# A change to a kernel

A Trainium2 kernel in Tile. Each change is traced through the code before it is run; then its result is given, and at the end why.

## The inputs

From the reference program:

~~~python
D_MODEL = 1024
BATCH = 1
SEQ = 512
DEPTH = 1
PLE_DIM = 256
RET_HEADS = 4
RET_QK_DIM = 256
RET_V_DIM = 512
RET_CHUNK = 128
MLA_HEADS = 8
MLA_NOPE_DIM = 128
MLA_ROPE_DIM = 64
MLA_QK_DIM = MLA_NOPE_DIM + MLA_ROPE_DIM
MLA_V_DIM = 128
MLA_Q_LORA = 384
MLA_KV_LORA = 256
ATTN_BLOCK = 128
D_FF = 4 * D_MODEL
ROPE_BASE = 10000.0
RMS_EPS = 1e-6
RET_QK_W = RET_HEADS * RET_QK_DIM
RET_V_W = RET_HEADS * RET_V_DIM
MLA_V_W = MLA_HEADS * MLA_V_DIM
IN_SIZES = (RET_QK_W, RET_QK_W, RET_V_W, RET_V_W, MLA_Q_LORA, MLA_KV_LORA, MLA_ROPE_DIM, D_MODEL, D_MODEL)
IN_WIDTH = sum(IN_SIZES)
kernel_name = "hybrid_retention_mla_gated_block"
_drawn_inputs = setup_inputs
def setup_inputs(seed: int = 0) -> dict:
    key = jax.random.key(seed)
    ks = jax.random.split(key, 24)
    def dense(k, shape, fan_in):
        return jax.random.normal(k, shape, jnp.float32) * (fan_in ** -0.5)
    def gain(k, n):
        return 1.0 + 0.05 * jax.random.normal(k, (DEPTH, n), jnp.float32)
    x = jax.random.normal(ks[0], (BATCH, SEQ, D_MODEL), jnp.float32)
    p = jax.random.normal(ks[1], (DEPTH, BATCH, SEQ, PLE_DIM), jnp.float32)
    offset = jax.random.randint(ks[2], (BATCH, 1), 0, 1024, dtype=jnp.int32)
    positions = offset + jnp.arange(SEQ, dtype=jnp.int32)[None, :]
    return {
        "x": x,
        "p": p,
        "positions": positions,
        "norm_mix": gain(ks[3], D_MODEL),
        "w_in": dense(ks[4], (DEPTH, D_MODEL, IN_WIDTH), D_MODEL),
        "ret_norm": gain(ks[5], RET_V_W),
        "q_lat_norm": gain(ks[6], MLA_Q_LORA),
        "kv_lat_norm": gain(ks[7], MLA_KV_LORA),
        "w_uq": dense(ks[8], (DEPTH, MLA_Q_LORA, MLA_HEADS * MLA_QK_DIM), MLA_Q_LORA),
        "w_ukv": dense(ks[9], (DEPTH, MLA_KV_LORA, MLA_HEADS * (MLA_NOPE_DIM + MLA_V_DIM)), MLA_KV_LORA),
        "q_norm": gain(ks[10], MLA_QK_DIM),
        "k_norm": gain(ks[11], MLA_QK_DIM),
        "w_br": dense(ks[12], (DEPTH, RET_V_W, D_MODEL), RET_V_W),
        "w_bm": dense(ks[13], (DEPTH, MLA_V_W, D_MODEL), MLA_V_W),
        "w_o": dense(ks[14], (DEPTH, D_MODEL, D_MODEL), D_MODEL),
        "norm_mlp": gain(ks[15], D_MODEL),
        "w_up": dense(ks[16], (DEPTH, D_MODEL, D_FF), D_MODEL),
        "w_down": dense(ks[17], (DEPTH, D_FF, D_MODEL), D_FF),
        "norm_ple": gain(ks[18], D_MODEL),
        "w_ple_gate": dense(ks[19], (DEPTH, D_MODEL, D_MODEL), D_MODEL),
        "w_ple": dense(ks[20], (DEPTH, PLE_DIM, D_MODEL), PLE_DIM),
    }
def setup_inputs(seed=0):
    import zlib
    import numpy as np
    out = dict(_drawn_inputs(seed))
    spreads = {}
    factors = {'ret_norm': 14.997,
     'q_lat_norm': 8.0,
     'kv_lat_norm': 8.0,
     'q_norm': 8.0,
     'k_norm': 8.0,
     'norm_ple': 61.116,
     'norm_mlp': 3.755}
    for name, (base, spread) in spreads.items():
        noise = np.random.default_rng([zlib.crc32(name.encode()), seed]).standard_normal(out[name].shape)
        drawn = base * np.exp(spread * noise) if base else spread * noise
        out[name] = __import__('jax').numpy.asarray(drawn.astype(out[name].dtype))
    for name, factor in factors.items():
        out[name] = (out[name] * factor).astype(out[name].dtype)
    return out
~~~

## The kernel

This version passes the check below. Parts that the changes do not touch are left out, as marked.

~~~python
from contextlib import ExitStack
import numpy as np
import concourse.bass as bass
import concourse.tile as tile
from concourse import mybir
from concourse._compat import with_exitstack
F32 = mybir.dt.float32
F32R = mybir.dt.float32r
I32 = mybir.dt.int32
AF = mybir.ActivationFunctionType
ALU = mybir.AluOpType
AX = mybir.AxisListType
P = 128
S = 512
D = 1024
RH, RQK, RV = 4, 256, 512
MH, NOPE, ROPE, VD = 8, 128, 64, 128
QL, KVL = 384, 256
QKD = NOPE + ROPE
DFF = 4096
EPS = 1e-6
O_RQ, O_RK, O_RV, O_RG, O_CQ, O_CKV, O_KR, O_GR, O_GM = 0, 1024, 2048, 4096, 6144, 6528, 6784, 6848, 7872
G_MIX, G_RET, G_QL, G_KVL, G_QN, G_QA, G_QB, G_KN, G_KR, G_MLP, G_PLE, G_N = (
    0, 8, 24, 27, 29, 30, 31, 32, 33, 34, 42, 50)
C_ID, C_MASK, C_IND, C_INVR, C_INVM, C_SGN, C_N = 0, 128, 256, 260, 261, 262, 263
NDYN, NKEEP, NW, NRAW, NDRAW, AHEAD, PREP, EARLY, PAD = 45, 16, 3, 6, 4, 1, 3, 1, 104
GROUPS = DFF // 1024
def _tiles(w, rows, cols):
    m = w[rows][:, cols]
    nk = m.shape[0] // P
    return m.reshape(nk, P, m.shape[1]).transpose(1, 0, 2).reshape(P, nk * m.shape[1])
def _rng(a, n):
    return np.arange(a, a + n)
def chunk_specs():
    spec = {}
    def add(key, name, rows, cols):
        spec[key] = (len(rows) // P * len(cols), lambda w: _tiles(w[name], rows, cols))
# ... lines 38 to 61 left out
        for key, name in (("bm", "w_bm"), ("o", "w_o"), ("pg", "w_ple_gate")):
            add((key, n), name, full, _rng(n * P, P))
    for h in range(RH):
        for key, o in (("rq", O_RQ), ("rk", O_RK)):
# ... lines 66 to 73 left out
    for kb in range(2):
        for fb in range(2):
            for q in range(RH // 2):
                for c in range(2):
                    add(("w", ("rv", q), kb, fb, c), "w_in", _rng(kb * S + c * 2 * P, 2 * P), _rng(O_RV + (2 * q + fb) * RV, RV))
            for h in range(RH):
                add(("w", ("rg", h), kb, fb, 0), "w_in", _rng(kb * S, S), _rng(O_RG + h * RV + fb * 256, 256))
    for gg in range(GROUPS):
# ... lines 82 to 90 left out
def constants():
# ... lines 92 to 97 left out
    c[:, C_INVM] = np.tile(10000.0 ** (-np.arange(32, dtype=np.float64) / 32), 4)
    c[64:96, C_SGN] = -1.0
    c[96:128, C_SGN] = 1.0
    log_g = np.log1p(-np.exp2(-5.0 - np.arange(RH)))
    diff = (np.arange(640) - 128)[None, :] - np.arange(P)[:, None]
    dec = np.where(diff >= 0, np.exp(np.maximum(diff, 0)[None] * log_g[:, None, None]), 0.0) * RQK ** -0.5
    return c, dec.astype(np.float32)
@with_exitstack
def trunk_layer(ctx: ExitStack, tc: tile.TileContext, xT, pT, pos, gains, const, decay, wstream, outT):
    nc = tc.nc
    cpool = ctx.enter_context(tc.tile_pool(name="cpool", bufs=1))
    small = ctx.enter_context(tc.tile_pool(name="small", bufs=3))
    small.tile([P, PAD], F32, tag="pad", name="pad", bufs=1)
    wpool = ctx.enter_context(tc.tile_pool(name="wpool", bufs=NW))
    keep = ctx.enter_context(tc.tile_pool(name="keep", bufs=NKEEP))
    spill = ctx.enter_context(tc.tile_pool(name="spill", bufs=1, space=bass.MemoryType.DRAM))
    head = ctx.enter_context(ExitStack())
    hpool = head.enter_context(tc.tile_pool(name="hpool", bufs=1))
    dyn = head.enter_context(tc.tile_pool(name="dyn", bufs=NDYN))
    psum = head.enter_context(tc.tile_pool(name="psum", bufs=8, space=bass.MemoryType.PSUM))
    tail = ctx.enter_context(ExitStack())
    hpool.tile([P, 128], F32, tag="pad", name="hpad")
    TT, STT, TS = nc.vector.tensor_tensor, nc.vector.scalar_tensor_tensor, nc.vector.tensor_scalar
    ACT = nc.scalar.activation
    def MM(*a, **k):
        return tc.keep_in_program_order(nc.tensor.matmul(*a, **k))
    def T(name, dtype=F32):
        return dyn.tile([P, S], dtype, tag="t", name=name)
    def K(name, dtype=F32):
        return keep.tile([P, S], dtype, tag="k", name=name)
    def B(name):
        return psum.tile([P, S], F32, tag="ps", name=name)
    def sm(name, m=4, keep=False):
        return small.tile([P, m], F32, tag=name if keep else f"s_{name}", name=name, bufs=1 if keep else 2)
    cst = cpool.tile([P, C_N], F32, tag="cst", name="cst")
    gn = cpool.tile([P, G_N], F32, tag="gn", name="gn")
    ones = cpool.tile([P, 32], F32, tag="ones", name="ones")
    maskr = hpool.tile([P, 3 * P], F32R, tag="maskr", name="maskr")
    identr = hpool.tile([P, P], F32R, tag="identr", name="identr")
    ath = hpool.tile([P, 1408], F32R, tag="ath", name="ath")
    atl = hpool.tile([P, 1408], F32R, tag="atl", name="atl")
    ident = cst[:, C_ID:C_ID + P]
    def g(col):
        return gn[:, col:col + 1]
    def at(j):
        o, n = ((640, 512), (256, 384), (1152, 256), (0, 256))[j]
        return ath[:, o:o + n], atl[:, o:o + n]
    spec = chunk_specs()
    offset, o = {}, 0
    for key, (width, _) in spec.items():
        offset[key] = o
        o += P * width
    steps, wt = [], {}
    def step(key, fn, *args):
        steps.append((key, fn, args))
    def chunk(key):
        width, o = spec[key][0], offset[key]
        fetched.add(key)
        return wstream[o:o + P * width].rearrange("(p c) -> p c", p=P)
    dw, fetched = {}, set()
    def prepare(key):
        if key[0] == "sw":
            _, blk, p, c = key
            def more(raw, kb, fb):
                nc.gpsimd.dma_start(raw, chunk(("w", blk, kb, fb, c)), accum_op=ALU.add)
            if p in (6, 4):
                return more(dw[blk, "t", c], *((0, 0) if p == 6 else (1, 0)))
            kb, fb = {1: (0, 0), 7: (0, 1), 2: (1, 0), 5: (0, 1), 3: (1, 1)}[p]
            nm = f"{blk[0]}{blk[1]}{p}{c}"
            if p == 7 and blk[0] == "dn":
                raw = tail_pool["w"].tile([P, 1024], F32, tag="draw", name="dr_" + nm, bufs=NDRAW)
            else:
                raw = wpool.tile([P, 1024], F32, tag="wraw", name="wr_" + nm, bufs=NRAW)
            nc.sync.dma_start(raw, chunk(("w", blk, kb, fb, c)))
            dw[blk, "t" if p == 7 else p, c] = raw
            if p == 7:
                more(raw, 1, 1)
            elif p == 5:
                more(raw, 0, 0)
            return
        width = spec[key][0]
        nm = "_".join(str(x) for x in key)
        raw = wpool.tile([P, width], F32, tag="wraw", name="wr_" + nm, padded_shape=[P, 1024], bufs=NRAW)
        nc.sync.dma_start(raw, chunk(key))
        dw[key] = raw
    def load_chunk(key):
        sign = 1.0
        if key[0] == "sw":
            _, blk, p, c = key
            raw = dw[blk, "t" if p in (7, 6, 4) else p, c]
            nm = f"{blk[0]}{blk[1]}{p}{c}"
            if p in (1, 4) and blk[0] != "dn":
                sign = -1.0
        else:
            raw = dw[key]
            nm = "_".join(str(x) for x in key)
        width = raw.shape[-1]
        hi = wpool.tile([P, width], F32R, tag="whi", name="wh_" + nm, padded_shape=[P, 1024])
        lo = wpool.tile([P, width], F32R, tag="wlo", name="wl_" + nm, padded_shape=[P, 1024])
        ACT(hi, raw, AF.Copy, scale=sign)
        if sign > 0:
            TT(lo, raw, hi.bitcast(F32), op=ALU.subtract)
        else:
            STT(lo, raw, sign, hi.bitcast(F32), op0=ALU.mult, op1=ALU.subtract)
        wt[key] = (hi, lo)
    def run_steps():
        order = list(dict.fromkeys(k for k, _, _ in steps if k is not None))
        rank = {k: i for i, k in enumerate(order)}
        loaded = prepared = len(wt)
        for key, fn, args in steps:
            if key is not None:
                while loaded < min(len(order), rank[key] + 1 + AHEAD):
                    if prepared == loaded:
                        prepare(order[prepared])
                        prepared += 1
                    load_chunk(order[loaded])
                    loaded += 1
                while prepared < min(len(order), rank[key] + 1 + PREP) and (tail_pool or order[prepared][0] == "sw"):
                    prepare(order[prepared])
                    prepared += 1
                fn(wt[key], *args)
            else:
                fn(*args)
        assert fetched == set(spec), fetched ^ set(spec)
    def mm3(ps, stat, mov, first, last, **k):
        (sh, sl), (mh, ml) = stat, mov
        MM(ps, sl, mh, start=first, stop=False, **k)
        MM(ps, sh, ml, start=False, stop=False, **k)
        MM(ps, sh, mh, start=False, stop=last, **k)
    def cut(pair, a, n=P):
        return pair[0][:, a:a + n], pair[1][:, a:a + n]
    def split(src, name, scale=None, hi=None, lo=None):
        hi = T(name + "h", F32R) if hi is None else hi
        lo = T(name + "l", F32R) if lo is None else lo
        if scale is None:
            ACT(hi, src, AF.Copy)
            TT(lo, src, hi.bitcast(F32), op=ALU.subtract)
        else:
            ACT(hi, src, AF.Copy, scale=scale)
            STT(lo, src, scale, hi.bitcast(F32), op0=ALU.mult, op1=ALU.subtract)
        return hi, lo
    def proj(ps, acts, w, base=0, stride=P, k0=0, k1=None):
        n = len(acts)
        for k in range(k0, n if k1 is None else k1):
            mm3(ps, cut(w, base + (k - k0) * stride), acts[k], k == 0, k == n - 1)
        return ps
    def rsqrt(y, a, m):
        t = sm(f"nt{m}", m)
        TS(y.bitcast(I32), a.bitcast(I32), 1, None, op0=ALU.logical_shift_right)
        TS(y.bitcast(I32), y.bitcast(I32), -1, 0x5F3759DF, op0=ALU.mult, op1=ALU.add)
        for _ in range(3):
            TT(t, y, y, op=ALU.mult)
            STT(t, t, -0.5, a, op0=ALU.mult, op1=ALU.mult)
            STT(y, t, 1.5, y, op0=ALU.add, op1=ALU.mult)
    def stats(st, sq, rows=P, mov=None, first=True, last=True):
        mov = ones[0:rows, 0:1] if mov is None else mov
        for b in range(4):
            MM(st[:, b], sq[0:rows, b * P:b * P + P], mov, start=first and b == 0, stop=last and b == 3,
               skip_group_check=True)
    def blocks(ps, c):
        return ps[:, 0:4 * c].rearrange("p (b c) -> p b c", c=c)
    def bcast(ps, col):
        for b in range(4):
            MM(ps[:, b * P:b * P + P], col(b).to_broadcast((P, P)), ident, is_transpose=True, start=b == 0,
               stop=b == 3, skip_group_check=True)
        return ps
    V = {}
    def aside(name, t):
        d = spill.tile([P, S], F32, tag=name, name=name + "d")
        nc.sync.dma_start(d, t)
        return d
    nc.scalar.dma_start(gn, gains)
    posi = dyn.tile([P, S], I32, tag="t", name="posi")
    nc.gpsimd.dma_start(cst, const)
    nc.gpsimd.dma_start(posi, pos.partition_broadcast(P))
    xs, xg = [], []
    for k in range(8):
        t = T(f"x{k}")
        nc.sync.dma_start(t, xT[:, k])
        xs.append(t)
        if k < 3:
            prepare(("a1", k))
            load_chunk(("a1", k))
            xg.append(split(t, f"xg{k}", g(G_MIX + k)))
    nc.vector.memset(ones, 1.0)
    nc.vector.memset(ath[:, 0:P].bitcast(F32), 0.0)
    nc.vector.memset(atl[:, 0:P].bitcast(F32), 0.0)
    nc.vector.memset(maskr.bitcast(F32), 0.0)
    def first_products(w, k):
        if k == 0:
            V["pA"] = [B(f"pA{n}") for n in range(3)]
        if k >= 3:
            xg.append(split(xs[k], f"xg{k}", g(G_MIX + k)))
        for n in range(3):
            mm3(V["pA"][n], cut(w, n * P), xg[k], k == 0, k == 7)
        ACT(xs[k], xs[k], AF.Square)
        if k:
            TT(xs[0], xs[0], xs[k], op=ALU.add)
    def latent_kv():
        V["ckv"] = [
            split(V["pA"][n], None, g(G_KVL + n), hi=K(f"ckv{n}h", F32R), lo=K(f"ckv{n}l", F32R)) for n in range(2)]
        sq = [T(f"sqkv{n}") for n in range(2)]
        for n in range(2):
            ACT(sq[n], V["pA"][n], AF.Square)
        sqk, kz = T("sqkr"), T("kz")
        ACT(sqk[0:ROPE], V["pA"][2][0:ROPE], AF.Square)
        ACT(kz, V["pA"][2], AF.Copy, scale=g(G_KR))
        TT(sq[0], sq[0], sq[1], op=ALU.add)
        V.update(sqkv=sq[0], sqkr=sqk, kz=kz)
    def latent_q(w, n):
        ps = proj(B(f"pcq{n}"), xg, w)
        V.setdefault("cq", []).append(
            split(ps, None, g(G_QL + n), hi=K(f"cq{n}h", F32R), lo=K(f"cq{n}l", F32R)))
        sq = T(f"sqcq{n}")
        ACT(sq, ps, AF.Square)
        if n:
            TT(V["sqcq"], V["sqcq"], sq, op=ALU.add)
        else:
            V["sqcq"] = sq
    def mean_rsqrt(name, st, n):
        a, r = sm(name + "a"), sm(name, keep=True)
        TS(a, st.rearrange("p b c -> p (b c)"), 1.0 / n, EPS, op0=ALU.mult, op1=ALU.add)
        rsqrt(r, a, 4)
        return r, a
    def x_stats():
        st = blocks(B("stx"), 1)
        stats(st, xs[0])
        V["rx"], _ = mean_rsqrt("rx", st, D)
        V["rx2"] = sm("rx2", keep=True)
        TT(V["rx2"], V["rx"], V["rx"], op=ALU.mult)
    def kv_stats():
        rx, rx2 = V["rx"], V["rx2"]
        pr = bcast(B("prx"), lambda b: rx[:, b:b + 1])
        V["rbc"] = T("rbc")
        ACT(V["rbc"], pr, AF.Copy)
        ps = B("stkv")
# ... lines 334 to 340 left out
        TT(rho, akv, rkv, op=ALU.mult)
        TT(rkv, rkv, rx, op=ALU.mult)
# ... lines 343 to 349 left out
    def q_stats():
        st = blocks(B("stcq"), 1)
        stats(st, V["sqcq"])
        acq, rcq = sm("acq"), sm("rcq")
        TT(acq, st[:, :, 0], V["rx2"], op=ALU.mult)
        TS(acq, acq, 1.0 / QL, EPS, op0=ALU.mult, op1=ALU.add)
        rsqrt(rcq, acq, 4)
        TT(rcq, rcq, V["rx"], op=ALU.mult)
        for i in (2, 3):
            TT(V["f2"][:, :, i], rcq, rcq, op=ALU.mult)
            TS(V["f1"][:, :, i], rcq, QKD ** -0.5, None, op0=ALU.mult)
    def trig(name, posf, inv):
        ang, kf, c_, s_ = T(name + "a"), T(name + "k"), T(name + "c"), T(name + "s")
        TS(ang, posf, inv, None, op0=ALU.mult)
        TS(kf, ang, 1.0 / (2 * np.pi), 12582912.0, op0=ALU.mult, op1=ALU.add)
        TS(kf, kf, 12582912.0, None, op0=ALU.subtract)
        rest = 2 * np.pi
        for bits in (7, 7, 7, 0):
# ... lines 368 to 375 left out
    def mask_parts():
        ACT(maskr[:, P:2 * P], cst[:, C_MASK:C_MASK + P], AF.Copy)
        ACT(identr, ident, AF.Copy)
    def sincos(ang, c_, s_):
        tc.keep_in_program_order(ACT(s_, ang, AF.Sin))
        tc.keep_in_program_order(ACT(c_, ang, AF.Sin, scale=0.5))
        ACT(c_, c_, AF.Square)
        TS(c_, c_, -2.0, 1.0, op0=ALU.mult, op1=ALU.add)
        return c_, s_
    def angles():
        posf = T("posf")
        nc.vector.tensor_copy(posf, posi)
        V["posf"] = posf
        V["am"] = trig("tm", posf, cst[:, C_INVM:C_INVM + 1])
    def tables():
        V["cm"], V["sn"] = sincos(*V["am"])
    def ret_angles():
        V["ar"] = trig("tr", V["posf"], cst[:, C_INVR:C_INVR + 1])
    def ret_sincos():
        V["cr"], V["sr"] = sincos(*V["ar"])
    def rotary_key():
        prh = bcast(B("prho"), lambda b: V["rho"][:, b:b + 1])
        t1, t2, kr, kz = T("t1"), T("t2"), T("krot"), V["kz"]
        TT(t1[0:64], kz[0:64], V["cm"][0:64], op=ALU.mult)
        STT(t2[0:64], kz[64:128], cst[64:128, C_SGN:C_SGN + 1], V["sn"][64:128], op0=ALU.mult, op1=ALU.mult)
        TT(t1[0:64], t1[0:64], t2[0:64], op=ALU.add)
        TT(kr[0:64], t1[0:64], prh[0:64], op=ALU.mult)
        TT(kr[64:128], t1[0:64], prh[0:64], op=ALU.mult)
        V["kp"] = split(kr, "kp")
    H = [dict() for _ in range(MH)]
    zm, mo = [None] * 8, [None] * MH
    def kq_head(w, h):
        for key, acts, base, gain in (("k", V["ckv"], 0, G_KN), ("q", V["cq"], 2 * P, G_QN)):
            ps = proj(B(f"p{key}{h}"), acts, w, base)
            H[h][key] = split(ps, f"{key}{h}", g(gain))
            H[h]["sq" + key] = T(f"sq{key}{h}")
            ACT(H[h]["sq" + key], ps, AF.Square)
    def value_pair(w, p):
        v = []
        for bb in range(2):
# ... lines 416 to 428 left out
    def query_rotary(w, gq):
        V["pa"] = proj(B(f"pqa{gq}"), V["cq"], w, 0, 2 * P)
        V["pb"] = proj(B(f"pqb{gq}"), V["cq"], w, P, 2 * P)
    def rotary_out(gq):
# ... lines 433 to 441 left out
        TT(o1, o1, t1, op=ALU.subtract)
        TT(o2, o2, t2, op=ALU.add)
        TT(sa, sa, sb, op=ALU.add)
        h1, l1 = split(o1, f"qr1{gq}")
        h2, l2 = split(o2, f"qr2{gq}")
        for i in range(4):
            t = dyn.tile([P, S], F32R, tag="qp", name=f"qp{gq}{i}", bufs=6)
# ... lines 449 to 452 left out
    def rotary_stats(gq):
        st = blocks(B(f"sqr{gq}"), 4)
        stats(st, V["sa"], mov=cst[:, C_IND:C_IND + 4])
        for i in range(2):
            ad = sm(f"ad{i}", 16).rearrange("p (b c) -> p b c", c=4)
            for c in range(2):
                nc.vector.tensor_copy(ad[:, :, c], V["skr"])
            TT(ad[:, :, 2:4], st[:, :, 2 * i:2 * i + 2], V["f2"][:, :, 2:4], op=ALU.mult)
            V["ad", 2 * gq + i] = ad
    def pair_sums(p):
        ps = B(f"sums{p}")
        for i, (h, key) in enumerate(((2 * p, "sqk"), (2 * p + 1, "sqk"), (2 * p, "sqq"), (2 * p + 1, "sqq"))):
            MM(ps[32 * i:32 * i + 32], ones, H[h][key], start=True, stop=True, tile_position=(0, 32 * i),
               skip_group_check=True)
        V["sums", p] = T(f"sums{p}")
        ACT(V["sums", p], ps, AF.Copy)
    def pair_stats(p):
        sums, ps = V["sums", p], B(f"st{p}")
# ... lines 471 to 483 left out
        for i in range(2):
            H[2 * p + i].update(rk=rb[:, :, i:i + 1], rq=rb[:, :, 2 + i:3 + i], nsc=nb[:, :, i])
    def head_factor(h):
        d = H[h]
        pb = bcast(B(f"pbk{h}"), lambda b: d["rk"][:, b])
        d["kf"] = T(f"kf{h}")
        ACT(d["kf"], pb, AF.Copy)
    def scores(h):
# ... lines 492 to 497 left out
        for b in range(4):
# ... lines 499 to 512 left out
            nc.vector.tensor_tensor_reduce(out=p, in0=ps[:, 0:used], in1=d["kf"][:, 0:used], scale=1.0, scalar=-3e38,
                                           op0=ALU.mult, op1=ALU.max, accum_out=mx[:, b:b + 1])
            cols.append(p)
        for b0, b1 in ((0, 2), (2, 4)):
            TT(ng[:, b0:b1], mx[:, b0:b1], d["nsc"][:, b0:b1], op=ALU.mult)
            for b in range(b0, b1):
                ACT(cols[b], cols[b], AF.Exp, bias=ng[:, b:b + 1], scale=d["rq"][:, b], accum_out=sums[:, b:b + 1])
            nc.vector.reciprocal(rs[:, b0:b1], sums[:, b0:b1])
            for b in range(b0, b1):
                TS(cols[b], cols[b], rs[:, b:b + 1], None, op0=ALU.mult)
        d["p"] = cols
    def transposes(h):
        pr = H[h]["p"]
        for nm, js, dst in (("a", (3, 1), 128), ("b", (0,), 640), ("c", (2,), 1152)):
            ps = B(f"pt{h}{nm}")
            o = 0
            for j in js:
                for b in range(j, 4):
                    MM(ps[:, o:o + P], pr[b][:, j * P:j * P + P], ident, is_transpose=True, start=o == 0,
                       stop=j == js[-1] and b == 3, skip_group_check=True)
                    o += P
            split(ps[:, 0:o], None, hi=ath[:, dst:dst + o], lo=atl[:, dst:dst + o])
    def attend(h):
        ps = B(f"mo{h}")
        for j in range(4):
            N = max(256, (4 - j) * P)
            mm3(ps[:, S - N:S], H[h]["v"][j], at(j), j == 0, j == 3)
        mo[h] = T(f"mo{h}")
        ACT(mo[h], ps, AF.Copy)
    gate_ps = {}
    def gate_m(w, n, half):
        if half == 0:
            gate_ps[n] = B(f"gm{n}")
        proj(gate_ps[n], xg, w, k0=4 * half, k1=4 * half + 4)
        if half == 1:
            t = T(f"zm{n}")
            TT(t, gate_ps[n], V["rbc"], op=ALU.mult)
            zm[n] = aside(f"zm{n}", t)
    def mo_split(h):
        mo[h] = split(mo[h], f"mos{h}", hi=K(f"mos{h}h", F32R), lo=K(f"mos{h}l", F32R))
    def branch_m(w, n):
        t = T(f"gb{n}")
        nc.sync.dma_start(t, zm[n])
        ps = proj(B(f"bm{n}"), mo, w)
        tc.keep_in_program_order(ACT(t, t, AF.Sigmoid))
        TT(t, t, ps, op=ALU.mult)
        zm[n] = aside(f"am{n}", t)
    ret, sgr, mixed = [None] * 8, [None] * 8, [None] * 8
    R = [dict(rog=[None] * 4, og=[]) for _ in range(RH)]
    xr, xn, XS = [], [], {}
    def norm_x(k):
        t = T(f"xr{k}")
        nc.sync.dma_start(t, xT[:, k])
        STT(t, t, g(G_MIX + k), V["rbc"], op0=ALU.mult, op1=ALU.mult)
        xr.append(t)
        xn.append(split(t, f"xn{k}"))
    def x_operands():
        lo_, hi_ = slice(0, 256), slice(256, 512)
        for p, k0, cs in ((1, 0, lo_), (2, 4, lo_), (4, 4, hi_)):
            XS[p] = [(xn[k0 + k][0][:, cs], xn[k0 + k][1][:, cs]) for k in range(4)]
        def keep_split(p, c, t):
            hl = split(t, None, hi=K(f"s{p}{c}h", F32R), lo=K(f"s{p}{c}l", F32R))
            XS.setdefault(p, []).extend(cut(hl, kk * 256, 256) for kk in range(2))
        ts = [T(f"sx{c}") for c in range(2)]
        for p in (7, 6, 5, 3):
            for c in range(2):
                t = T(f"sy{c}") if p == 5 else ts[c]
                for kk in range(2):
                    k, o = 2 * c + kk, t[:, kk * 256:kk * 256 + 256]
                    if p == 7:
                        TT(o, xr[k][:, hi_], xr[k][:, lo_], op=ALU.subtract)
                    elif p == 6:
                        TT(o, xr[4 + k][:, hi_], o, op=ALU.subtract)
                    elif p == 5:
                        TT(o, xr[k][:, hi_], xr[4 + k][:, hi_], op=ALU.subtract)
                    else:
                        TT(o, xr[4 + k][:, lo_], o, op=ALU.subtract)
                keep_split(p, c, t)
    CHAIN = {1: "a", 6: "a", 5: "a", 3: "a", 7: "c", 4: "c", 2: "b"}
    def seven_out(c, p, ps, name):
        if p in (1, 7, 6):
            to = {1: 11, 7: 22, 6: 21}[p]
            c[to] = T(f"{name}{to}")
            ACT(c[to], ps, AF.Copy, scale=1.0 if p == 7 else -1.0)
            return None
        if p == 3:
            return 12, ps
        to = {2: 11, 5: 22, 4: 21}[p]
        TT(c[to], c[to], ps, op=ALU.subtract if p == 4 else ALU.add)
        return to, c[to]
    rvps, rvc = {}, {}
    def ret_v(w, q, p, c):
        ch = CHAIN[p]
# ... lines 606 to 609 left out
        for k in range(2):
            for i in range(2):
                mm3(rvps[ch][i], cut(XS[p][2 * c + k], i * P), cut(w, k * S, S), p in (1, 7, 2) and c + k == 0,
                    c + k == 2, skip_group_check=True)
        if c == 1:
            for i in range(2):
                done = seven_out(rvc["c"][i], p, rvps[ch][i], f"cv{q}{i}_")
                if done:
                    blk, t = done
                    R[2 * q + blk % 10 - 1].setdefault("v", [None] * 4)[2 * (blk // 10 - 1) + i] = split(t, f"rv{q}{blk}{i}")
    def ret_qk(w, h, key, n, half=None):
        d = R[h]
        if half is None:
            ps = proj(B(f"{key}{h}{n}"), xn, w)
        else:
            if half == 0:
                d["half"] = B(f"{key}{h}{n}")
            ps = proj(d["half"], xg, w, k0=4 * half, k1=4 * half + 4)
            if half == 0:
                return
# ... lines 630 to 634 left out
        else:
            a0, b0 = d[key]
            TT(a0, a0, a, op=ALU.subtract)
            TT(b0, b0, b, op=ALU.add)
            if half is not None:
                TT(a0, a0, V["rbc"], op=ALU.mult)
                TT(b0, b0, V["rbc"], op=ALU.mult)
            d[key] = (split(a0, f"{key}x{h}"), split(b0, f"{key}y{h}"))
    def ret_scores(h):
        d = R[h]
        dec = hpool.tile([P, 640], F32, tag="dec", name=f"dec{h}")
        tc.keep_in_program_order(nc.sync.dma_start(dec, decay[h]))
        for j in range(4):
            N = max(256, (4 - j) * P)
            ps = B(f"rs{h}{j}")
            for c in range(2):
                mm3(ps[:, 0:N], cut(d["rk"][c], j * P), cut(d["rq"][c], S - N, N), c == 0, c == 1)
            s32 = T(f"s{h}{j}")
            d0 = P + S - N - j * P
            TT(s32[:, 0:N], ps[:, 0:N], dec[:, d0:d0 + N], op=ALU.mult)
            split(s32[:, 0:N], None, hi=at(j)[0], lo=at(j)[1])
    def ret_attend(h):
        d = R[h]
        for m in range(4):
            ps = B(f"ro{h}{m}")
            for j in range(4):
                N = max(256, (4 - j) * P)
                mm3(ps[:, S - N:S], cut(d["v"][j], m * P), at(j), j == 0, j == 3)
            t, sq = T(f"og{h}{m}"), T(f"sqo{h}{m}")
            ACT(t, ps, AF.Copy, scale=g(G_RET + 4 * h + m))
            d["og"].append(t)
            ACT(sq, ps, AF.Square)
            if m:
                TT(d["sq"], d["sq"], sq, op=ALU.add)
            else:
                d["sq"] = sq
    def ret_stats(h):
        st = blocks(B(f"so{h}"), 1)
        stats(st, R[h]["sq"])
        R[h]["r"], _ = mean_rsqrt(f"ro{h}", st, RV)
    def ret_factor(h):
        r = R[h]["r"]
        R[h]["bc"] = bcast(B(f"pbo{h}"), lambda b: r[:, b:b + 1])
        for m in range(4):
            TT(R[h]["og"][m], R[h]["og"][m], R[h]["bc"], op=ALU.mult)
    rgps = {}
    def ret_gate(w, h, p):
        ch, d = CHAIN[p], R[h]
        if p in (1, 7, 2):
            rgps[ch] = B(f"rg{h}{p}")
        ps = rgps[ch]
        for o in range(2):
            for k in range(4):
                mm3(ps[:, o * 256:o * 256 + 256], cut(w, k * 256 + o * P), XS[p][k], p in (1, 7, 2) and o + k == 0,
                    o == 1 and k == 3, skip_group_check=True)
        done = seven_out(d.setdefault("z", {}), p, ps, f"z{h}_")
        if done:
            blk, z = done
            sg = T(f"sg{h}{blk}")
            tc.keep_in_program_order(ACT(sg, z, AF.Sigmoid))
            if blk == 12:
                d["z"][12] = T(f"z{h}_12")
            TT(d["z"][blk], z, sg, op=ALU.mult)
    def ret_gated(h):
        d = R[h]
        for m in range(4):
            for r in range(2):
                cs, z = slice(r * 256, r * 256 + 256), d["z"][10 * (r + 1) + 1 + m // 2]
                TT(d["og"][m][:, cs], d["og"][m][:, cs], z[:, m % 2 * 256:m % 2 * 256 + 256], op=ALU.mult)
            d["rog"][m] = split(d["og"][m], f"rog{h}{m}")
    def branch_r(w, h, half):
        for i in range(2):
            n = 2 * half + i
            ps = proj(B(f"br{h}{n}"), R[h]["rog"], w, i * P, 2 * P)
            if h < RH - 1:
                t = T(f"rt{h}{n}")
                ACT(t, ps, AF.Copy)
                if h == 0:
                    ret[n] = aside(f"ret{n}", t)
                else:
                    nc.gpsimd.dma_start(ret[n], t, accum_op=ALU.add)
            else:
                TT(ret[n], ret[n], ps, op=ALU.add)
    def reload(n):
        for l, nm in ((ret, "re"), (zm, "ze")):
            t = T(f"{nm}{n}")
            nc.sync.dma_start(t, l[n])
            l[n] = t
    def gate_r(w, n, half=None):
        if half is None:
            ps = proj(B(f"gr{n}"), xn, w)
        else:
            if half == 0:
                gate_ps["r", n] = B(f"gr{n}")
            ps = proj(gate_ps["r", n], xg, w, k0=4 * half, k1=4 * half + 4)
            if half == 0:
                return
# ... lines 732 to 736 left out
    def mix(n):
        if n < EARLY:
            ACT(sgr[n], sgr[n], AF.Sigmoid)
        TT(ret[n], ret[n], sgr[n], op=ALU.mult)
        TT(ret[n], ret[n], zm[n], op=ALU.add)
        mixed[n] = split(ret[n], f"mix{n}")
    x2g, x3g = [], [None] * 8
    x2d = spill.tile([P, 8, S], F32, tag="x2d", name="x2d")
    tail_pool = {}
    def out_proj(w, n):
        t = T(f"xr{n}")
        nc.sync.dma_start(t, xT[:, n])
        ps = proj(B(f"wo{n}"), mixed, w)
        TT(t, t, ps, op=ALU.add)
        nc.sync.dma_start(x2d[:, n], t)
        x2g.append(split(t, f"x2g{n}", g(G_MLP + n), hi=K(f"x2g{n}h", F32R), lo=K(f"x2g{n}l", F32R)))
        sq = T(f"sq2{n}") if n else keep.tile([P, S], F32, tag="sum", name="sq2", bufs=1)
        ACT(sq, t, AF.Square)
# ... lines 755 to 758 left out
    def open_tail():
        head.close()
        t = tail.enter_context
        tail_pool["a"] = t(tc.tile_pool(name="tacts", bufs=1, reuse_waits="tile"))
        tail_pool["w"] = t(tc.tile_pool(name="tw", bufs=NDRAW, reuse_waits="tile"))
        tail_pool["p"] = t(tc.tile_pool(name="tpsum", bufs=4, space=bass.MemoryType.PSUM, reuse_waits="tile"))
        V["stx2"] = PP("stx2")
    def PP(name):
        return tail_pool["p"].tile([P, 2, S], F32, tag="pp", name=name)
    def A(name, shape, tag, bufs, dtype=F32):
        return tail_pool["a"].tile([P, *shape], dtype, tag=tag, name=name, bufs=bufs)
    def token_stats(name, key):
        st = blocks((V["stx2"] if name == "x2" else PP("st" + name))[:, 0], 1)
        stats(st, V[key])
        V["r" + name], _ = mean_rsqrt("r" + name, st, D)
    def token_factor(name):
        pb = bcast(PP("pb" + name)[:, 0], lambda b: V["r" + name][:, b:b + 1])
        V["bc" + name] = keep.tile([P, S], F32, tag="bc", name="bc" + name, bufs=1)
        ACT(V["bc" + name], pb, AF.Copy)
    up_ps, F, X = {}, {}, {}
    def up(w, gg, n):
        if n % 2 == 0:
            up_ps[gg, n // 2] = PP(f"up{gg}{n}")
        proj(up_ps[gg, n // 2][:, n % 2], x2g, w)
    def up_out(gg, pair):
        if pair % 2 == 0:
            F[gg, pair // 2] = A(f"f{gg}{pair // 2}", (4, S), "f", 4)
        u, ps = F[gg, pair // 2][:, pair % 2 * 2:pair % 2 * 2 + 2], up_ps[gg, pair]
        for i in range(2):
            STT(u[:, i], ps[:, i], 0.0, V["bcx2"], op0=ALU.max, op1=ALU.mult)
        ACT(u, u, AF.Square)
    def xsplit(gg, p, src, scale=None):
        hi = A(f"ch{gg}{p}", (4, 256), "ch", 3, F32R)
        lo = A(f"cl{gg}{p}", (4, 256), "cl", 3, F32R)
        X[gg, p] = split(src, None, scale, hi=hi, lo=lo)
    def combine(gg, p):
        f1, f2 = F[gg, 0], F[gg, 1]
        a11, a21, a12, a22 = f1[:, :, 0:256], f1[:, :, 256:512], f2[:, :, 0:256], f2[:, :, 256:512]
        def tmp(nm):
            return A(f"{nm}_{gg}", (4, 256), "cs", 2)
        if p == 1:
            xsplit(gg, p, a11, -1.0)
        elif p == 7:
            X["s"] = tmp("s")
            TT(X["s"], a21, a11, op=ALU.subtract)
            xsplit(gg, p, X["s"])
        elif p in (6, 3):
            TT(X["s"], a22 if p == 6 else a12, X["s"], op=ALU.subtract)
            xsplit(gg, p, X["s"])
# ... lines 808 to 817 left out
    def down(w, gg, p, c):
        if c == 0:
            dps[p] = dps[onto[p]] if p in onto else PP(f"dn{gg}{p}")
        hi, lo = X[gg, p]
        for k in range(2):
            for i in range(2):
                cs = slice(i * P, i * P + P)
                mm3(dps[p][:, i], (hi[:, 2 * c + k, cs], lo[:, 2 * c + k, cs]), cut(w, k * S, S),
                    p not in onto and c + k == 0, c + k == 2, skip_group_check=True)
    def down_out(gg, p):
        if "d" not in dps:
            dps["d"] = [A(f"d{h}", (2, D), "d", 2) for h in range(2)]
        d = dps["d"]
        c11, c12, c21, c22 = d[0][:, :, 0:S], d[0][:, :, S:D], d[1][:, :, 0:S], d[1][:, :, S:D]
        to, sign = {1: (c11, -1), 7: (c22, 1), 6: (c21, -1), 2: (c11, 1), 5: (c22, 1), 4: (c21, -1), 3: (c12, 1)}[p]
        if gg == 0 and p in (1, 7, 6, 3):
            ACT(to, dps[p], AF.Copy, scale=float(sign))
        else:
            TT(to, to, dps[p], op=ALU.add if sign > 0 else ALU.subtract)
    def ple_in():
        t = A("praw", (2, S), "cs", 2)
        nc.sync.dma_start(t, pT)
        V["pph"] = A("pph", (2, S), "pph", 1, F32R)
        V["ppl"] = A("ppl", (2, S), "ppl", 1, F32R)
        split(t, None, hi=V["pph"], lo=V["ppl"])
    pw, x3 = [], []
    def ple(w, n):
        if n % 2 == 0:
            V["pw"] = A(f"pw{n // 2}", (4, S), "f", 4)
        t, ps = V["pw"][:, n % 2 * 2:n % 2 * 2 + 2], PP(f"pw{n}")
        for i in range(2):
            proj(ps[:, i], [(V["pph"][:, k], V["ppl"][:, k]) for k in range(2)], w, (n % 2 * 2 + i) * P, 4 * P)
        ACT(t, ps, AF.Copy)
        pw.extend([t[:, 0], t[:, 1]])
    def reload_x2():
        for j in range(2):
            t = A(f"x3{j}", (4, S), "x3" if j else "f", 1 if j else 4)
            nc.sync.dma_start(t, x2d[:, 4 * j:4 * j + 4])
            x3.append(t)
    def turn(n):
        ps, t = PP(f"tr{n}"), x3[n // 2][:, n % 2 * 2:n % 2 * 2 + 2]
# ... lines 859 to 862 left out
        TT(t, t, ps, op=ALU.add)
        for i in range(2):
            x3g[2 * n + i] = split(t[:, i], None, g(G_PLE + 2 * n + i), hi=K(f"x3g{2 * n + i}h", F32R),
                                   lo=K(f"x3g{2 * n + i}l", F32R))
        sq = A(f"sq3{n}", (2, S), "cs", 2)
        ACT(sq, t, AF.Square)
        if n == 0:
# ... lines 870 to 872 left out
        if n == 3:
            V["sq3"] = keep.tile([P, S], F32, tag="sum", name="sq3", bufs=1)
            TT(V["sq3"], V["sq3p"][:, 0], V["sq3p"][:, 1], op=ALU.add)
    pg_ps = {}
    def ple_gate(w, n, part=None, cuts=1):
        N = S // cuts
        if n not in pg_ps:
            pg_ps[n] = [PP(f"pg{n}{c}")[:, 0, 0:N] for c in range(cuts)]
        for c, ps in enumerate(pg_ps[n]):
            for k in range(8) if part is None else range(4 * part, 4 * part + 4):
                mm3(ps, cut(w, k * P), cut(x3g[k], c * N, N), k == 0, k == 7)
    def ple_out(n):
        N = S // len(pg_ps[n])
        z = A(f"zg{n}", (S,), "z", 2)
        for c, ps in enumerate(pg_ps[n]):
            cs = slice(c * N, c * N + N)
            TT(z[:, cs], ps, V["bcx3"][:, cs], op=ALU.mult)
            ACT(z[:, cs], z[:, cs], AF.Sigmoid)
            TT(z[:, cs], z[:, cs], pw[n][:, cs], op=ALU.mult)
            TT(z[:, cs], z[:, cs], x3[n // 4][:, n % 4, cs], op=ALU.add)
            nc.sync.dma_start(outT[n * P:n * P + P, cs], z[:, cs])
    fillers = [(("gm", n, half), gate_m, n, half) for n in range(8) for half in range(2)]
    fillers += [((key, 0, n, half), ret_qk, 0, key, n, half) for key in ("rq", "rk") for n in range(2) for half in range(2)]
    fillers += [(("gr", n, half), gate_r, n, half) for n in range(EARLY) for half in range(2)]
    def fill(n=1):
        for _ in range(n):
            if fillers and fillers[0][0] is None:
                step(*fillers.pop(0))
            if fillers:
                step(*fillers.pop(0))
    for k in range(8):
        step(("a1", k), first_products, k)
    step(None, latent_kv)
    step(("cq", 0), latent_q, 0)
# ... lines 907 to 911 left out
    step(("cq", 2), latent_q, 2)
    fill(2)
    step(None, rotary_key)
    step(None, q_stats)
    step(("v", 0), value_pair, 0)
    step(("qr", 0), query_rotary, 0)
    step(("kq", 0), kq_head, 0)
    step(None, mask_parts)
    step(("kq", 1), kq_head, 1)
    step(None, rotary_out, 0)
    fill(3)
    step(None, rotary_stats, 0)
    step(None, pair_sums, 0)
    fill(1)
    step(None, pair_stats, 0)
    fill(2)
    step(None, ret_angles)
    step(None, ret_sincos)
    step(None, head_factor, 0)
    step(None, head_factor, 1)
    for h in range(MH):
        p, more = h // 2, h + 2 < MH
        step(None, scores, h)
        if h % 2 == 0:
            if more:
                step(("kq", h + 2), kq_head, h + 2)
            else:
                fill(2)
            if h:
                step(None, attend, h - 1)
            if more:
                step(("kq", h + 3), kq_head, h + 3)
            else:
                fill(1)
            if h == 2:
                step(("qr", 1), query_rotary, 1)
            step(None, transposes, h)
            if h == 2:
                step(None, rotary_out, 1)
            fill(1)
        else:
            if more:
                if h == 3:
                    step(None, rotary_stats, 1)
                step(None, pair_sums, p + 1)
                step(("v", p + 1), value_pair, p + 1)
                step(None, pair_stats, p + 1)
            else:
                fill(1)
            step(None, attend, h - 1)
            fill(1)
            step(None, transposes, h)
            if more:
                step(None, head_factor, h + 1)
                step(None, head_factor, h + 2)
            fill(1)
        for i in range(3 if h >= 6 else 0):
            step(None, mo_split, 3 * (h - 6) + i)
    fill(1)
    step(None, attend, MH - 1)
    step(None, mo_split, MH - 2)
    fill(len(fillers))
    step(None, mo_split, MH - 1)
    for n in range(8):
        step(("bm", n), branch_m, n)
        step(None, norm_x, n)
    step(None, x_operands)
    for h in range(RH):
        for key in ("rq", "rk"):
            for n in range(2 if h else 0):
                step((key, h, n), ret_qk, h, key, n)
        left = [(("br", h - 1, k), branch_r, h - 1, k) for k in range(4 if h else 0)]
        for p in (1, 7, 2, 6, 5, 4, 3) if h % 2 == 0 else ():
            for c in range(2):
                step(("sw", ("rv", h // 2), p, c), ret_v, h // 2, p, c)
            if left:
                step(*left.pop(0))
        for st in left:
            step(*st)
        for p in (1, 7):
            step(("sw", ("rg", h), p, 0), ret_gate, h, p)
        step(None, ret_scores, h)
        for p in (2, 6):
            step(("sw", ("rg", h), p, 0), ret_gate, h, p)
        step(None, ret_attend, h)
        step(("sw", ("rg", h), 5, 0), ret_gate, h, 5)
        step(None, ret_stats, h)
        for p in (4, 3):
            step(("sw", ("rg", h), p, 0), ret_gate, h, p)
        step(None, ret_factor, h)
        step(None, ret_gated, h)
    for n in range(8):
        step(None, reload, n)
    for n in range(EARLY, EARLY + 2):
        step(("gr", n), gate_r, n)
    for k in range(4):
        step(("br", RH - 1, k), branch_r, RH - 1, k)
        step(None, mix, 2 * k)
        for n in (EARLY + 2 * k + 2, EARLY + 2 * k + 3):
            if n < 8:
                step(("gr", n), gate_r, n)
        step(None, mix, 2 * k + 1)
    for n in range(8):
        step(("o", n), out_proj, n)
    step(None, open_tail)
    def up_pair(gg, pair):
        for n in (2 * pair, 2 * pair + 1):
            step(("up", gg, n), up, gg, n)
            if (gg, n) == (0, 0):
                step(None, token_stats, "x2", "sq2")
            elif (gg, n) == (0, 1):
                step(None, token_factor, "x2")
        step(None, up_out, gg, pair)
# ... lines 1025 to 1029 left out
    for gg in range(GROUPS):
        u = 0
        for p in seq if gg + 1 < GROUPS else [1, 7, 2, "u", 6, "u", 5, 4, 3]:
# ... lines 1033 to 1044 left out
            if p != 3:
                step(None, combine, gg, order[i + 1])
            elif gg + 1 < GROUPS:
                step(None, combine, gg + 1, 1)
            if gg == GROUPS - 1 and p == 6:
# ... lines 1050 to 1073 left out
def _host(inputs):
# ... lines 1075 to 1077 left out
    def cols(a):
        return np.ascontiguousarray(a.reshape(-1, P).T)
    qa, qb = v["q_norm"][128:160], v["q_norm"][160:192]
    ka, kb = v["k_norm"][128:160], v["k_norm"][160:192]
    gains = np.concatenate([
        cols(v["norm_mix"]), cols(v["ret_norm"]), cols(v["q_lat_norm"]), cols(v["kv_lat_norm"]),
        v["q_norm"][:128, None], np.tile(qa, 4)[:, None], np.tile(qb, 4)[:, None],
        v["k_norm"][:128, None], np.concatenate([ka, kb, kb, ka])[:, None],
        cols(v["norm_mlp"]), cols(v["norm_ple"])], axis=1)
    const, dec = constants()
    stream = np.concatenate([fn(w).reshape(-1) for _, fn in chunk_specs().values()])
    return {
        "xT": np.ascontiguousarray(x.T.reshape(8, P, S).transpose(1, 0, 2)),
        "pT": np.ascontiguousarray(np.asarray(inputs["p"])[0, 0].T.reshape(2, P, S).transpose(1, 0, 2)),
        "pos": np.ascontiguousarray(np.asarray(inputs["positions"])[0]),
        "gains": np.ascontiguousarray(gains),
        "const": const,
        "decay": dec,
        "wstream": stream,
    }
def kernel(**inputs):
    import concourse.bacc as _bacc
    from concourse.bass_utils import run_bass_kernel_spmd as _run
    arrays = _host(inputs)
    nc = _bacc.Bacc("TRN2", target_bir_lowering=False, num_devices=1)
    args = [nc.dram_tensor(n, a.shape, mybir.dt.from_np(a.dtype), kind="ExternalInput").ap() for n, a in arrays.items()]
    args.append(nc.dram_tensor("outT", (D, S), F32, kind="ExternalOutput").ap())
    with tile.TileContext(nc) as tc:
        trunk_layer(tc, *args)
    r = _run(nc, [arrays], core_ids=[0])
    return np.ascontiguousarray(r.results[0]["outT"].T)[None]
~~~

## The check

Each version is built for the chip and then run in the instruction-level simulator with its race detector on. The run must end, and the outputs must be finite and agree with the reference within bounds. A version can fail by a data race, a semaphore race, a deadlock, NaN or inf, wrong values, a read of memory that it has not written, or a refusal by the build. The simulator fills memory that was never written with NaN and refuses most reads of bytes that still belong to an earlier tile. Tile gives a tile its slot at its first write; tiles of one tag take their slots in the order in which the code first writes them, while other ready work may be reordered; a deadlock over slots is found when the kernel is built.

## Change 1, to the kernel above

~~~diff
--- before.py
+++ after.py
@@ -178,7 +178,7 @@
         width = spec[key][0]
         nm = "_".join(str(x) for x in key)
         raw = wpool.tile([P, width], F32, tag="wraw", name="wr_" + nm, padded_shape=[P, 1024], bufs=NRAW)
-        nc.sync.dma_start(raw, chunk(key))
+        tc.keep_in_program_order(nc.sync.dma_start(raw, chunk(key))) if key[0] == "a1" else nc.sync.dma_start(raw, chunk(key))
         dw[key] = raw
     def load_chunk(key):
         sign = 1.0
@@ -203,7 +203,7 @@
     def run_steps():
         order = list(dict.fromkeys(k for k, _, _ in steps if k is not None))
         rank = {k: i for i, k in enumerate(order)}
-        loaded = prepared = len(wt)
+        loaded, prepared = len(wt), len(dw)
         for key, fn, args in steps:
             if key is not None:
                 while loaded < min(len(order), rank[key] + 1 + AHEAD):
@@ -264,21 +264,22 @@
     V = {}
     def aside(name, t):
         d = spill.tile([P, S], F32, tag=name, name=name + "d")
-        nc.sync.dma_start(d, t)
+        nc.gpsimd.dma_start(d, t)
         return d
-    nc.scalar.dma_start(gn, gains)
     posi = dyn.tile([P, S], I32, tag="t", name="posi")
-    nc.gpsimd.dma_start(cst, const)
-    nc.gpsimd.dma_start(posi, pos.partition_broadcast(P))
     xs, xg = [], []
     for k in range(8):
-        t = T(f"x{k}")
-        nc.sync.dma_start(t, xT[:, k])
-        xs.append(t)
-        if k < 3:
+        xs.append(T(f"x{k}"))
+        tc.keep_in_program_order(nc.scalar.dma_start(xs[k], xT[:, k]))
+        if k == 0:
+            tc.keep_in_program_order(nc.scalar.dma_start(gn, gains))
+        if k < 6:
             prepare(("a1", k))
-            load_chunk(("a1", k))
-            xg.append(split(t, f"xg{k}", g(G_MIX + k)))
+    tc.keep_in_program_order(nc.sync.dma_start(cst, const))
+    tc.keep_in_program_order(nc.sync.dma_start(posi, pos.partition_broadcast(P)))
+    for k in range(3):
+        load_chunk(("a1", k))
+        xg.append(split(xs[k], f"xg{k}", g(G_MIX + k)))
     nc.vector.memset(ones, 1.0)
     nc.vector.memset(ath[:, 0:P].bitcast(F32), 0.0)
     nc.vector.memset(atl[:, 0:P].bitcast(F32), 0.0)
@@ -566,28 +567,30 @@
         STT(t, t, g(G_MIX + k), V["rbc"], op0=ALU.mult, op1=ALU.mult)
         xr.append(t)
         xn.append(split(t, f"xn{k}"))
-    def x_operands():
+    def x_operand(p):
         lo_, hi_ = slice(0, 256), slice(256, 512)
-        for p, k0, cs in ((1, 0, lo_), (2, 4, lo_), (4, 4, hi_)):
+        if p in (1, 2, 4):
+            k0, cs = {1: (0, lo_), 2: (4, lo_), 4: (4, hi_)}[p]
             XS[p] = [(xn[k0 + k][0][:, cs], xn[k0 + k][1][:, cs]) for k in range(4)]
-        def keep_split(p, c, t):
-            hl = split(t, None, hi=K(f"s{p}{c}h", F32R), lo=K(f"s{p}{c}l", F32R))
-            XS.setdefault(p, []).extend(cut(hl, kk * 256, 256) for kk in range(2))
-        ts = [T(f"sx{c}") for c in range(2)]
-        for p in (7, 6, 5, 3):
-            for c in range(2):
-                t = T(f"sy{c}") if p == 5 else ts[c]
-                for kk in range(2):
-                    k, o = 2 * c + kk, t[:, kk * 256:kk * 256 + 256]
-                    if p == 7:
-                        TT(o, xr[k][:, hi_], xr[k][:, lo_], op=ALU.subtract)
-                    elif p == 6:
-                        TT(o, xr[4 + k][:, hi_], o, op=ALU.subtract)
-                    elif p == 5:
-                        TT(o, xr[k][:, hi_], xr[4 + k][:, hi_], op=ALU.subtract)
-                    else:
-                        TT(o, xr[4 + k][:, lo_], o, op=ALU.subtract)
-                keep_split(p, c, t)
+            return
+        if p == 7:
+            V["sx"] = [T(f"sx{c}") for c in range(2)]
+        XS[p] = []
+        for c in range(2):
+            t = T(f"sy{c}") if p == 5 else V["sx"][c]
+            for kk in range(2):
+                k, o = 2 * c + kk, t[:, kk * 256:kk * 256 + 256]
+                if p == 7:
+                    TT(o, xr[k][:, hi_], xr[k][:, lo_], op=ALU.subtract)
+                elif p == 6:
+                    TT(o, xr[4 + k][:, hi_], o, op=ALU.subtract)
+                elif p == 5:
+                    TT(o, xr[k][:, hi_], xr[4 + k][:, hi_], op=ALU.subtract)
+                else:
+                    TT(o, xr[4 + k][:, lo_], o, op=ALU.subtract)
+            new = T if p == 7 else K
+            hl = split(t, None, hi=new(f"s{p}{c}h", F32R), lo=new(f"s{p}{c}l", F32R))
+            XS[p].extend(cut(hl, kk * 256, 256) for kk in range(2))
     CHAIN = {1: "a", 6: "a", 5: "a", 3: "a", 7: "c", 4: "c", 2: "b"}
     def seven_out(c, p, ps, name):
         if p in (1, 7, 6):
@@ -945,41 +948,56 @@
                 fill(1)
             if h == 2:
                 step(("qr", 1), query_rotary, 1)
+            if h == 0:
+                fill(1)
             step(None, transposes, h)
             if h == 2:
                 step(None, rotary_out, 1)
-            fill(1)
-        else:
+            if h:
+                fill(1)
+        else:
+            if more:
+                step(None, pair_sums, p + 1)
+                step(("v", p + 1), value_pair, p + 1)
+            else:
+                fill(1)
+            step(None, attend, h - 1)
             if more:
                 if h == 3:
                     step(None, rotary_stats, 1)
-                step(None, pair_sums, p + 1)
-                step(("v", p + 1), value_pair, p + 1)
                 step(None, pair_stats, p + 1)
-            else:
-                fill(1)
-            step(None, attend, h - 1)
             fill(1)
             step(None, transposes, h)
+            fill(1)
             if more:
                 step(None, head_factor, h + 1)
                 step(None, head_factor, h + 2)
-            fill(1)
         for i in range(3 if h >= 6 else 0):
             step(None, mo_split, 3 * (h - 6) + i)
     fill(1)
     step(None, attend, MH - 1)
     step(None, mo_split, MH - 2)
     fill(len(fillers))
+    step(None, norm_x, 0)
+    step(None, norm_x, 1)
     step(None, mo_split, MH - 1)
     for n in range(8):
         step(("bm", n), branch_m, n)
-        step(None, norm_x, n)
-    step(None, x_operands)
+        if n < 2:
+            step(None, norm_x, 2 + n)
+        elif n == 2:
+            step(None, x_operand, 7)
+        elif n < 7:
+            step(None, norm_x, n + 1)
+    for p in (1, 2, 6, 5, 4, 3):
+        step(None, x_operand, p)
     for h in range(RH):
         for key in ("rq", "rk"):
             for n in range(2 if h else 0):
                 step((key, h, n), ret_qk, h, key, n)
+                if (key, n) == ("rq", 0):
+                    step(None, ret_factor, h - 1)
+                    step(None, ret_gated, h - 1)
         left = [(("br", h - 1, k), branch_r, h - 1, k) for k in range(4 if h else 0)]
         for p in (1, 7, 2, 6, 5, 4, 3) if h % 2 == 0 else ():
             for c in range(2):
@@ -998,12 +1016,13 @@
         step(None, ret_stats, h)
         for p in (4, 3):
             step(("sw", ("rg", h), p, 0), ret_gate, h, p)
-        step(None, ret_factor, h)
-        step(None, ret_gated, h)
     for n in range(8):
         step(None, reload, n)
     for n in range(EARLY, EARLY + 2):
         step(("gr", n), gate_r, n)
+        if n == EARLY:
+            step(None, ret_factor, RH - 1)
+            step(None, ret_gated, RH - 1)
     for k in range(4):
         step(("br", RH - 1, k), branch_r, RH - 1, k)
         step(None, mix, 2 * k)
~~~

### Trace

1. Hunks in order.
- `prepare`: the a1 weight DMAs on sync are pinned in program order (tag `wraw`, 6 slots).
- `run_steps`: `prepared` starts at `len(dw)`.
- `aside`: the spill DMA moves from sync to gpsimd.
- Head: the x loads and `gn` go on scalar, six a1 chunks are fetched, `cst` and `posi` go on sync, and three chunks are split afterwards.
- `x_operand(p)`: replaces `x_operands`. The p=7 splits use `T` (tag `t`, 45 slots) instead of `K` (tag `k`, 16).
- Schedule: fills, `rotary_stats`, `attend` and `pair_stats` are reordered. `norm_x` is earlier. `ret_factor`/`ret_gated` move behind the first `ret_qk` of the next head, or behind one `gr`.

2. Chunk counters. Do six prefetched chunks disagree with the loader? `len(wt)` is 3 and `len(dw)` is 6. At rank 0, `loaded < 2` is false. At rank 2, chunk 3 is loaded from `dw`. At rank 4, chunk 5 is loaded and `loaded` becomes 6. At rank 5, `prepared == loaded` prepares a1/6 in the slot of a1/0, whose readers were emitted in the head. Six raws fit `NRAW=6`. Closed.

3. Head. `gn` is written before `split(xs[k], ..., g(G_MIX + k))`. `cst` and `posi` are written before any step reads them. `posi` is I32 to I32, so no cast is needed; a DMA source may repeat under the Trainium skill's DMA page, and plain copies are legal on SP and ACT. The slot of `posi` now follows x0..x7, which frees nothing needed earlier. Closed.

4. `aside` on gpsimd. `ret[n]` is written, then accumulated by `nc.gpsimd.dma_start(ret[n], t, accum_op=ALU.add)`. The skill's DMA page says one queue does not order data. Does anything? Both name the same DRAM tile, so Tile tracks the write-after-write dependency and emits the wait. The accumulates of heads 1 and 2 already rely on such a wait. Closed by the tile dependency.

5. `x_operand` values. `norm_x` 0 and 1 run before the branch loop, then 2 at n=0 and 3 at n=1; `x_operand(7)` at n=2 reads `xr[0..3]`. n=3..6 give `norm_x` 4..7. Then p=1,2,6,5,4,3 follow: p=6 reads `V["sx"]` left by p=7, p=5 uses `sy`, and p=3 reads the p=6 result. The sums equal the old ones, and each XS key exists before its first use. Closed.

6. Tag `k`. At n=2 the 16 `mos` tiles are still read by later `branch_m`, so a K tile for p=7 would wait on them; `T` avoids that. p=6,5,3 take 12 K slots after branch 7. Closed.

7. Schedule around the heads. In the odd head, `rotary_stats(1)` still precedes `pair_stats(2)`, which is the first that could need its `ad`. `pair_sums` still precedes `pair_stats`. `attend(h-1)` still precedes `transposes(h)`, which overwrites `ath`. The insides of `pair_stats` are left out. `ret_factor(h-1)` reads `R[h-1]["r"]`, set by `ret_stats`; `ret_gated(h-1)` gives `rog` before `branch_r(h-1)`. For head 3 it stands before `br` 3. Closed.

8. Tag `t`, attention exit. Four new long-lived tiles, `s70h`, `s70l`, `s71h`, `s71l`, stay until `ret_gate(w, 3, 7)`. Do 45 slots hold? After `norm_x(7)`: xr 8, xn 16, sx 2, s7 4, rq/rk of head 0 8, cr/sr 2, `sgr[0]` 1 (its allocation is left out; in-place `ACT(sgr[n], sgr[n], ...)` shows an on-chip tile), rbc 1. That is 42. `sy` adds 2 after rbc dies: 43. Closed.

9. Head 0, `ret_v`. Base: xn 16, s7 4, cr/sr 2, sgr 1, rq/rk 8 = 31. v grows to 16, so 47. Is this stuck? When the last v split waits, PE can still run `ret_gate` 1 and 7 and the four `rs` matmuls: banks 1 + 2 + 4 = 7 of 8. These free rq/rk (8 tiles) without any T write. The old code at 43 + 2 z + 1 s32 = 46 resolves in the same way, which settles its 46 against 45. Not stuck.

10. Head 2, p=2: 23 + rog 8 + rq/rk 8 + c11, c22 4 = 43, and the second split wants a 46th slot. Banks a 2 and c 2 are held; br2 and br3 use 4, making 8. All matmuls on rog can finish, freeing 8. Not stuck, with no bank to spare.

11. Head 1, `ret_qk`. Before it: xn 16, s7 4, cr/sr 2, sgr 1, `R[1]["v"]` 8 = 31, plus og 4 and z 4 = 39. rq n=0 leaves two products: 41. `ret_gated(0)` peaks at 43 and leaves rog 8 in place of og and z: 41. rq n=1 ends with four split tiles: 43. rk n=0 adds two: 45, every slot taken. rk n=1 then needs `a` and `b` for `TT(a0, a0, a, ...)`; their creation is in the left-out lines, but the printed lines need them beside a0 and b0.

12. Can anything release a slot there? xn, s7, cr/sr and sgr have readers far later. v of head 1 is read in `ret_attend(1)`, behind `ret_scores(1)`, which needs the rk being built. rq likewise. rog is read by all eight `br0{n}` products, and the last reads all of it. PE could run ahead into them, but the rk n=1 bank stays held until `a` and `b` read it, leaving 7 banks for 8 outputs. Each `br` bank drains through `T(f"rt{h}{n}")`, which comes later in tag order than `a`. So `br07` never starts, rog stays, and `a` has no slot. With four tiles fewer, as before the change, the same point needs 43.

13. What softens this? If `sgr[0]` is not in tag `t`, 44 are held; `a` gets a slot, a0 is updated, `b` follows, the bank frees, and eight `br` outputs fit eight banks, so the cycle opens. The deciding line is in the left-out part of `gate_r`; a plain `T` is the likely form.

14. Weighing. Values, DRAM ordering and the head loads close. The four p=7 tiles in tag `t` push head 1 (and likewise head 3) to a 46th slot, with a cycle through v, rog and the held PSUM bank. The forecast is a slot deadlock at build, less than certain because of the unseen `sgr` tile and `ret_qk` lines.

Verdict before the run: it deadlocks (chance of passing: 42 in 100).

### Result

The version deadlocked.

~~~text
DeadlockException: Deadlock detected!
Tile rka11_3896 (needed by I-3898, InstTensorTensor from kernel.py::634) is waiting for a slot of tag 't' of pool 'dyn' (bufs=45); all of that tag's slots are held by gr0_2627, rka10_3861, rkb10_3862, rog00h_3763, rog00l_3764, rog01h_3769, rog01l_3770, rog02h_3775, rog02l_3776, rog03h_3781, rog03l_3782, rqx1h_3822, rqx1l_3823, rqy1h_3826, rqy1l_3827, rv0120h_3342, rv0120l_3343, rv0121h_3346, rv0121l_3347, rv0220h_3250, rv0220l_3251, rv0221h_3255, rv0221l_3256, s70h_2776, s70l_2777, s71h_2782, s71l_2783, trc_940, trs_941, xn0h_2632, xn0l_2633, xn1h_2639, xn1l_2640, xn2h_2687, xn2l_2688, xn3h_27 [cut]
Tile wr_rk_2_0_4510 (needed by I-4511, InstDMACopy from kernel.py::181) is waiting for a slot of tag 'wraw' of pool 'wpool' (bufs=6); all of that tag's slots are held by wr_rg120_4039, wr_rg130_4225, wr_rg150_4111, wr_rg170_3998, wr_rq_2_0_4408, wr_rq_2_1_4442.
Tile wh_rg120_4107 (needed by I-4109, InstActivation from kernel.py::197) is waiting for a slot of tag 'whi' of pool 'wpool' (bufs=3); all of that tag's slots are held by wh_br_0_3_3992, wh_rg110_4035, wh_rg170_4075.
Tile br07_4058 (needed by I-4059, InstMatmult from kernel.py::123) is waiting for a slot of tag 'ps' of pool 'psum' (bufs=8); all of that tag's slots are held by br00_3916, br01_3933, br02_3956, br03_3973, br04_4001, br05_4018, br06_4041, rk11_3871.
If the tiles on a line above must be live at the same time, raise bufs= for their tag or give some of them another tag.
  line 1124, in kernel: with tile.TileContext(nc) as tc:
~~~

## Trying a fix

Steps 11 and 12 found it: `rka11` is refused while `gr0` and `s70h`–`s71l` sit among 45 slots; `rk11` and seven `br` banks block `br07`. The `t` line is cut within `xn`. `new = T` set it off; tag `qp`, likely idle after scores, supplies four slots, also for head 3.

~~~diff
--- before.py
+++ after.py
@@ -589,5 +589,6 @@
                 else:
                     TT(o, xr[4 + k][:, lo_], o, op=ALU.subtract)
-            new = T if p == 7 else K
+            def new(name, dtype):
+                return dyn.tile([P, S], dtype, tag="qp", name=name, bufs=6) if p == 7 else K(name, dtype)
             hl = split(t, None, hi=new(f"s{p}{c}h", F32R), lo=new(f"s{p}{c}l", F32R))
             XS[p].extend(cut(hl, kk * 256, 256) for kk in range(2))
~~~

Head 1 then holds 41 tiles of tag `t` where it held 45, so `a` and `b` fit and the `rk11` bank drains. No space is added, and the early splits stay. Two risks remain: a left-out late reader of the `qp` tiles, and head 3's moved `ret_gated`, which after sixteen reloads and one new gate tile likely peaks at 44. Both look acceptable, though the second has only one spare slot. Chance of passing: 80 in 100.

The patched version passed the check.

The run confirms that with the p=7 splits in tag `qp` every slot is found and the check passes; the patched version was not run on a chip. The patch cures the fault for the check and gives up nothing the change set out to do. That `qp` is free after scores was a guess at left-out lines, and the pass agrees with it. The forecast peak of 44 at head 3 was not measured.

## Why change 1 failed

By the check's text, tiles of one tag are first written in the order in which the code writes them. An output that is already in PSUM therefore cannot drain through a later tile of a full tag, and its bank stays taken.

Before the change, the p=7 splits used `K`, and tag `k` had room for them beside the s6, s5 and s3 tiles. The same point in tag `t` then peaked at 43 of 45 with both new products counted.

On a chip. The build stops while the instructions are being ordered, so no program exists and nothing reaches a chip.

The trace in hindsight. Steps 11 and 12 decided it, and they hold. Steps 11 to 13 rested on left-out lines of `ret_qk` and `gate_r`. The message settles the doubt in step 13: `gr0_2627` holds a slot of tag `t`.

The failing version had ordered head 0 by the point where it stopped, which agrees with step 9. Step 10's tight head 2 and step 14's "likewise head 3" were not reached. The patched version gets past both heads with four fewer tiles in tag `t`, so it does not test those two counts.

To carry over. When a change moves long-lived tiles into another tag, count that tag's live tiles at each later peak, and check whether the last readers of some held tile can run before the full tag gives out another slot. A reader can depend on such a slot directly, or, as here, through a PSUM bank whose drain writes a later tile of that tag.
